# A change to a kernel

A Trainium2 kernel in raw Bass. Each change is traced through the code before it is run; then its result is given, and at the end why.

## The inputs

From the reference program:

~~~python
D_MODEL = 1024
BATCH = 1
SEQ = 512
DEPTH = 1
CHUNK = 64
Q_BLOCK = 128
HEAD_DIM = 64
H_FOX = 8
H_CHK = 8
W_FOX = H_FOX * HEAD_DIM
W_CHK = H_CHK * HEAD_DIM
LEFT_CHUNKS = 8
MAX_REL = 128
N_REL = 2 * MAX_REL + 1
N_BRANCH = 2
D_FF = 4 * D_MODEL
EPS = 1e-6
NEG = -1e30
N_IN = 3 * W_FOX + H_FOX + 3 * W_CHK + N_BRANCH * D_MODEL
SPLITS = tuple(np.cumsum([W_FOX, W_FOX, W_FOX, H_FOX, W_CHK, W_CHK, W_CHK]).tolist())
DEPTH_2 = 2
N_EVEN = (DEPTH_2 + 1) // 2
N_ODD = DEPTH_2 // 2
DN_ALPHA = (2.0 * DEPTH_2) ** 0.25
DN_BETA = (8.0 * DEPTH_2) ** -0.25
LN_EPS = 1e-5
RMS_EPS = 1e-6
GLA_HEADS = 4
GLA_DK = 64
GLA_DV = 128
GLA_GATE_RANK = 16
GLA_TAU = 16.0
GLA_QK = GLA_HEADS * GLA_DK
GLA_V = GLA_HEADS * GLA_DV
GLA_SPLITS = (GLA_QK, GLA_QK, GLA_V, GLA_V, GLA_GATE_RANK)
GLA_IN = sum(GLA_SPLITS)
GLA_OFFSETS = tuple(int(o) for o in np.cumsum(GLA_SPLITS)[:-1])
RW_HEADS = 8
RW_N = 64
RW_W = RW_HEADS * RW_N
RW_DECAY_RANK = 64
RW_A_RANK = 64
RW_GATE_RANK = 160
def setup_inputs(seed=0):
    out = dict(first_inputs(seed))
    for name, value in second_inputs(seed + 1).items():
        if name != "x":
            out[name + "_2"] = value
    return out
def setup_inputs(seed=0):
    import zlib
    import numpy as np
    out = dict(_drawn_inputs(seed))
    spreads = {}
    factors = {'norm1': 7.732,
     'norm2': 3.188,
     'gla_gate_b_2': 7.721,
     'gla_norm_g_2': 8.0,
     'rwkv_w2_2': 2.979,
     'rwkv_a0_2': 8.0,
     'rwkv_k_k_2': 8.0,
     'rwkv_k_a_2': 8.0,
     'rwkv_r_k_2': 3.261,
     'rwkv_ln_g_2': 8.0,
     'rwkv_ln_b_2': 8.0,
     'mla_q_norm_g_2': 8.0,
     'mla_w_q_b_2': 3.131,
     'mla_kv_norm_g_2': 8.0}
    for name, (base, spread) in spreads.items():
        noise = np.random.default_rng([zlib.crc32(name.encode()), seed]).standard_normal(out[name].shape)
        drawn = base * np.exp(spread * noise) if base else spread * noise
        out[name] = __import__('jax').numpy.asarray(drawn.astype(out[name].dtype))
    for name, factor in factors.items():
        out[name] = (out[name] * factor).astype(out[name].dtype)
    return out
~~~

## The kernel

This version passes the check below. Parts that the changes do not touch are left out, as marked.

~~~python
import math
from contextlib import ExitStack
import numpy as np
import concourse.bass as bass
from concourse import mybir
F32 = mybir.dt.float32
F32R = mybir.dt.float32r
BF16 = mybir.dt.bfloat16
I32 = mybir.dt.int32
ACT = mybir.ActivationFunctionType
ALU = mybir.AluOpType
AX = mybir.AxisListType
# ... lines 13 to 16 left out
NT = T // P
# ... lines 18 to 22 left out
RNCH = T // RC
# ... lines 24 to 37 left out
    def __init__(self, eng, signal, before=0):
        self.eng, self.counter, self.before, self.n = eng, signal, before, 0
# ... lines 40 to 43 left out
class Core:
# ... lines 45 to 55 left out
    def sig(self, name):
        if name not in self.counters:
            self.counters[name] = Signal(self.ctx.enter_context(self.nc.semaphore(name)))
        return self.counters[name]
    def ended(self, **counts):
        for name, n in counts.items():
# ... lines 62 to 71 left out
def constants(core, A):
    nc, ctx = core.nc, core.ctx
    core.x = core.sb(ctx, "x", [P, KD, T])
    core.ident = core.sb(ctx, "ident", [P, P])
    core.ones = core.sb(ctx, "ones", [P, 32])
    core.mean_ones = core.sb(ctx, "mean_ones", [P, P])
    core.head_ones = core.sb(ctx, "head_ones", [P, P])
    core.centre = core.sb(ctx, "centre", [P, P])
    core.head_ident = core.sb(ctx, "head_ident", [P, HD])
    core.chunk_mask = core.sb(ctx, "chunk_mask", [P, P], BF16)
    core.tri = core.sb(ctx, "tri", [P, 2, P])
    core.in_chunk = core.sb(ctx, "in_chunk", [P, CPT, HD])
    core.scan_keep = core.sb(ctx, "scan_keep", [P, T])
    core.pick_pair_head = core.sb(ctx, "pick_pair_head", [P, 4, P])
    core.of_own_half = core.sb(ctx, "of_own_half", [P, HD])
# ... lines 87 to 97 left out
    places, at = [], 0
    for name, src in vectors:
# ... lines 100 to 102 left out
        places.append((name, src, at, n))
        at += n
    core.places, core.row_tiles = places, -(-at // P)
    core.vec = core.sb(ctx, "vec", [P, core.row_tiles * P])
    core.v = {name: core.vec[:, at:at + n] for name, _, at, n in places}
# ... lines 108 to 143 left out
    core.AH = core.sb(ctx, "act_hi", [P, KD, T], F32R)
    core.AL = core.sb(ctx, "act_lo", [P, KD, T], F32R)
class Span:
    def __init__(self, signal, n):
        self.sem, self.before = signal.sem, signal.base
        signal.base += n
    def at(self, n):
        return self.sem, n + self.before
# ... lines 152 to 165 left out
        self.pair, self.which = pair, which
# ... lines 167 to 195 left out
        load.before, self.users[room] = self.users.get(room), load
# ... lines 197 to 321 left out
EDGE = 4
# ... lines 323 to 328 left out
class Gemm:
    BANKS, FEW = 6, 2
    def __init__(self, core, ctx, jobs, norms=(), first_parts=9, slots=5, few_banks=None, bank=None, given=0, few_first=None,
                 pair=None, ahead=None, home=None):
        self.core, self.ctx, self.weights, self.jobs, self.early = core, ctx, core.weights, jobs, first_parts
# ... lines 334 to 346 left out
        while n < len(tiles):
            behind = next((name for name in norms if starts[name] == n + EDGE), None)
            ahead = next((name for name in norms if starts[name] == n), None)
            if behind or ahead:
                self.edges[behind or ahead, "tail" if behind else "head"] = len(self.subs)
                for h in range(2):
                    for i in range(EDGE):
                        group = 1 if behind else (EDGE, 2)[h] if i == 0 else 0 if i < (EDGE, 2)[h] else 1
# ... lines 355 to 363 left out
        few, before = False, {}
# ... lines 365 to 594 left out
    def __init__(self, core, g, jobs, norm, high_at, low_at, sums_at, made_at, extra, extra_free, splits, free=None,
                 high_free=None):
        self.core, self.g, self.w, self.norm, self.splits, self.free = core, g, core.weights, norm, splits, free
# ... lines 598 to 618 left out
        core, half, w = self.core, T // 2, self.w
# ... lines 620 to 639 left out
        before = None
# ... lines 641 to 724 left out
        for k, after in enumerate(self.splits):
# ... lines 726 to 764 left out
        for k, after in enumerate(self.splits):
# ... lines 766 to 826 left out
class Shift(Hook):
# ... lines 828 to 833 left out
    def vector_after(self, e, n):
        if n == self.behind:
# ... lines 836 to 843 left out
    def __init__(self, core, alpha=1.0, x_ready=always):
# ... lines 845 to 875 left out
class SevenRelu(ReluSquared):
    DVE_STEPS, DVE_TAKES = (0, 0), (0, 1)
    def __init__(self, core, tiles, *places):
        super().__init__(*places)
# ... lines 880 to 993 left out
    def __init__(self, core, src, high, low, after=(-1,) * KD):
        self.src, self.high, self.low, self.after = src, high, low, after
# ... lines 996 to 998 left out
        for k, after in enumerate(self.after):
# ... lines 1000 to 1002 left out
        for k, after in enumerate(self.after):
# ... lines 1004 to 1013 left out
        self.tile, self.func, self.after = tile, func, after
        self.done = Span(core.sig("through"), len(after))
    def scalar_after(self, e, n):
        for k, after in enumerate(self.after):
# ... lines 1018 to 1023 left out
        self.k, self.cols, self.h, self.after, self.before = k, cols, h, after, before
class Norm(Hook):
    RING, LATE_SQUARES, POOL_LOWS = T * 4, False, (1, 3, 5)
    def __init__(self, core, src, n, squares, high=None, low=None, in_place=True, g=None, b=None, eps=0.0, features=D,
                 spans=HALVES, level=(-1, -1), root=(0, 0), scale=(-1, -1), ready=None, readers=(), lane=0, free=None, free_bank=None):
        self.core, self.src, self.n, self.high, self.low, self.in_place = core, src, n, high, low, in_place
# ... lines 1030 to 1047 left out
        place = 0
        for i, q in enumerate(squares):
            q.n, width = i, q.cols.stop - q.cols.start
            place = -(-place // width) * width
            q.at = place % self.RING
            place += width
# ... lines 1054 to 1188 left out
class LayerNorm(Norm):
    LATE_SQUARES, POOL_LOWS = True, (1, 3)
    def __init__(self, core, mean=(0, 0), centre=(-1, -1), **kinds):
# ... lines 1192 to 1197 left out
    def gpsimd(self, e):
# ... lines 1199 to 1205 left out
        for h, span in enumerate(HALVES):
            for i in range(EDGE - 1):
                e.wait_ge(*self.ready(EDGE + i, h))
                e.wait_ge(*self.totalled.at(EDGE - 1 + h * (EDGE - 1) + i))
                e.tensor_tensor(total[:, span], total[:, span], self.src(EDGE + i)[:, span], ALU.add)\
# ... lines 1211 to 1236 left out
    def tensor(self, e, a, b):
        for h, span in enumerate(HALVES):
            if a <= self.mean_before[h] < b:
                out = self.core.stat_bank[h][:, 0:T // 2]
                e.wait_ge(*self.totalled.at(self.totals[h]))
                e.matmul(out, self.core.mean_ones[:, :], self.core.norm_total[:, span], start=True, stop=False)
                e.wait_ge(*self.ready(self.n - 1, h))
                e.matmul(out, self.core.mean_ones[:, :], self.src(self.n - 1)[:, span], start=False, stop=True)\
# ... lines 1245 to 1258 left out
def norm_space(core, ctx, layer_norms=True, at=None, bank=None):
# ... lines 1260 to 1265 left out
    core.norm_squares = buffer("norm_squares", [P, Norm.RING])
    core.norm_stat = buffer("norm_stat", [P, 2, 3, P])
    if layer_norms:
        core.norm_total = buffer("norm_total", [P, T])
    else:
        core.norm_y = buffer("norm_y", [P, 4, T // 2])
    core.stat_bank = bank or [core.ps(ctx, f"norm_bank{n}", [P, T]) for n in range(2)]
# ... lines 1273 to 1276 left out
def behind(core, gemm, name, before, **kinds):
# ... lines 1278 to 1284 left out
def rms_between(core, g, name, before, g_vec, in_place):
    tail, head, a, b, kinds = behind(core, g, name, before, g=g_vec, in_place=in_place, eps=1e-6)
# ... lines 1287 to 1292 left out
def ln_between(core, g, name, before, layer, half):
    tail, head, a, b, kinds = behind(core, g, name, before, g=core.v[f"ln_g{layer}{half}"],
# ... lines 1295 to 1297 left out
    return LayerNorm(core, squares=squares, mean=(a + 1.5, head + 0.5), centre=(a, b), level=(a + 1, b),
                     root=(a + 4.0, head + 3.25), scale=([(b - 1, 0, 4, 2, 1), (b, 4, KD, 2, 0)], b), **kinds)
WINDOW = 2 * P
class Start(Hook):
    EARLY, LATE = (0, 1), (2, 3)
    def __init__(self, core, ctx, A, x_tok_at, scratch_at, bank):
        self.core, self.source, self.bank = core, A["x"][0].rearrange("(t p) d -> t p d", p=P), bank
# ... lines 1305 to 1313 left out
        self.loaded_g, self.loaded_rows = Span(core.sig("loaded_g"), 16), Span(core.sig("loaded_rows"), 16 * len(core.places))
# ... lines 1315 to 1328 left out
    def sync_first(self, e):
        core, weights = self.core, self.core.weights
# ... lines 1331 to 1336 left out
        for _, src, at, n in core.places:
# ... lines 1338 to 1340 left out
        core, g = self.core, self.gemm
# ... lines 1342 to 1346 left out
        core.n_ident = chain.n
# ... lines 1348 to 1350 left out
        core.n_masks = chain.n
    def tensor(self, e, a, b):
# ... lines 1353 to 1365 left out
        for place, t in enumerate(self.LATE, 1):
            if a <= place < b:
                self.turn(e, t)
        if a <= 3 < b:
            e.wait_ge(*self.kept_x.at(2 * NT))
            e.wait_ge(*self.loaded_rows.at(16 * len(self.core.places)))
# ... lines 1372 to 1452 left out
class PairAttention(Hook):
# ... lines 1454 to 1456 left out
    def __init__(self, core, bank, places, queries, keys, values, out, added, ready, before=None, apart=False, turn=2,
                 split=None):
        self.core, self.UNITS = core, len(places)
        self.PAIRS = self.UNITS // 8
        self.TURN, self.VALUES, self.OUT, self.RING = turn, turn + 1, turn + 2, turn + 1
        last, step = places[-1], places[-1] - places[-2]
        self.places = list(places) + [last + step * (n + 1) for n in range(self.OUT + 1)]
        self.queries, self.keys, self.values, self.out, self.added, self.ready = queries, keys, values, out, added, ready
        self.before, self.apart, self.split = before, apart, split
# ... lines 1466 to 1477 left out
    def steps_in(self, a, b):
        return [m for m in self.steps if a <= self.places[m] < b]
# ... lines 1480 to 1608 left out
def pair_attention_space(core, ctx, at=None):
# ... lines 1610 to 1614 left out
    core.pair_attention_space = ([tile[:, n, :] for tile in probs for n in range(tile.shape[1])], probs_T,
                                 core.sb(ctx, "far_min", [P, 4]), core.sb(ctx, "neg_max", [P, 4]), core.sb(ctx, "exp_sums", [P, 4]),
                                 core.sb(ctx, "inverse_sums", [P, 4]))
class WideMask(Hook):
    def __init__(self, core, ctx):
        self.core, self.tile = core, core.sb(ctx, "wide_mask", [P, T], BF16)
# ... lines 1621 to 1652 left out
class Forget(Hook):
    def __init__(self, core, ctx, fa, scratch_at, forget_bias, qs, ks):
        H = 8
        self.H, self.core, self.fa, self.qs, self.ks, self.forget_bias = H, core, fa, qs, ks, forget_bias
# ... lines 1657 to 1663 left out
    def place(self, g, n):
        self.g, self.n = g, n
    def wait(self, e):
        e.wait_ge(*self.row.at(16))
        e.wait_ge(*self.ones.at(1))
    def vector_after(self, e, n):
        z, steps = self.z[:, :], self.steps
        if n == self.n:
            e.wait_ge(*self.loaded.at(16))
            e.wait_ge(*self.g.act_of(self.g.subs[n]))
            e.memset(self.one[:, :], 1.0)
            e.tensor_scalar(z, self.fa[0:self.H, :], self.bias[:, 0:1], None, ALU.add).then_inc(steps.sem, 1)
            e.wait_ge(*steps.at(1))
            e.scalar_tensor_tensor(out=self.mag[:, :], in0=z, scalar=-1.0, in1=z, op0=ALU.mult, op1=ALU.max)\
             .then_inc(steps.sem, 1)
        if n == self.n + 2:
            e.wait_ge(*self.exps.at(2))
            e.scalar_tensor_tensor(out=self.log_f[:, :], in0=z, scalar=0.0, in1=self.soft[:, :], op0=ALU.min,
                                   op1=ALU.subtract).then_inc(steps.sem, 1)
            e.wait_ge(*steps.at(3))
            e.tensor_tensor_scan(self.cum[:, :], self.one[:, :], self.log_f[:, :], 0.0, ALU.mult, ALU.add)\
             .then_inc(steps.sem, 1)
            e.wait_ge(*steps.at(4))
            e.tensor_scalar(self.cum[:, :], self.cum[:, :], -1.0, None, ALU.mult).then_inc(steps.sem, 1)
    def scalar_after(self, e, n):
        if n == self.n + 1:
            e.wait_ge(*self.steps.at(2))
            e.activation(self.mag[:, :], self.mag[:, :], ACT.Exp, scale=-1.0).then_inc(self.exps.sem, 1)
            e.wait_ge(*self.exps.at(1))
            e.activation(self.soft[:, :], self.mag[:, :], ACT.Ln, bias=1.0).then_inc(self.exps.sem, 1)
    def gpsimd_first(self, e):
        e.dma_start(self.bias[:, :], self.forget_bias[0].rearrange("(h o) -> h o", o=1)).then_inc(self.loaded.sem, 16)
        e.memset(self.qs[HD:HD + 1, :, :], -1.0).then_inc(self.ones.sem, 1)
        e.wait_ge(*self.ones.at(1))
    def gpsimd(self, e):
        e.wait_ge(*self.steps.at(5))
        e.dma_start(self.ks[HD:HD + 1, :, :].rearrange("p h t -> p (h t)"), self.cum[:, :]).then_inc(self.row.sem, 16)
EXTENDED = MAX_REL * 2 + 1 + P - 1
class Relative(Hook):
    def __init__(self, core, ctx, rel_bias, scratch, near, window, extended_at):
        H = 8
        self.H, self.core, self.rel_bias, self.scratch, self.near, self.window = H, core, rel_bias, scratch, near, window
        self.ext = core.alias("rel_extended", [H, EXTENDED], F32, extended_at)
        self.far = core.sb(ctx, "rel_far", [P, H])
        self.loaded, self.extended = Span(core.sig("rel_loaded"), 16), Span(core.sig("rel_extended"), 1)
        self.stored, self.windows = Span(core.sig("rel_stored"), 16), Span(core.sig("rel_windows"), 32)
        self.made = Span(core.sig("rel_made"), 2)
    def wait(self, e):
        e.wait_ge(*self.made.at(2))
    def gpsimd_first(self, e):
        e.dma_start(self.ext[:, 0:2 * MAX_REL + 1], self.rel_bias[0]).then_inc(self.loaded.sem, 16)
    def gpsimd(self, e):
        H, last, ext, near = self.H, 2 * MAX_REL, self.ext, self.near
        e.wait_ge(*self.loaded.at(16))
        e.tensor_copy(ext[:, last + 1:EXTENDED], ext[:, last:last + 1].broadcast_to([H, EXTENDED - last - 1]))\
         .then_inc(self.extended.sem, 1)
        e.wait_ge(*self.extended.at(1))
        e.dma_start(self.scratch, ext[:, :]).then_inc(self.stored.sem, 16)
        e.wait_ge(*self.stored.at(16))
        e.dma_start(self.window[:, :, :], bass.AP(self.scratch.tensor, 1, [[1, P], [EXTENDED, H], [1, WINDOW]]))\
         .then_inc(self.windows.sem, 16)
        e.dma_start(self.far[:, :], bass.AP(self.scratch.tensor, last, [[0, P], [EXTENDED, H]]),
                    allow_slow_non_contiguous=True).then_inc(self.windows.sem, 16)
        e.wait_ge(*self.windows.at(32))
        e.tensor_tensor(near[:, :, :], spread(self.far[:, :], WINDOW, 2), self.window[:, :, ::-1], ALU.subtract)\
         .then_inc(self.made.sem, 1)
        e.wait_ge(*self.made.at(1))
        e.tensor_tensor(near[:, :, WINDOW - P:WINDOW], near[:, :, WINDOW - P:WINDOW],
                        spread(self.core.chunk_mask[:, :], H), ALU.add).then_inc(self.made.sem, 1)
class Rope(Hook):
    STEPS = 12
    def __init__(self, core, ctx, A, scratch_at, first):
        self.core, self.first, self.tiles = core, first, []
        self.positions, self.freq = A["positions_2"], A["rope_freq"]
        self.pos = core.alias("rope_pos", [P, T], I32, scratch_at)
        self.turns, self.over, self.angle, self.shifted = (
            core.alias(f"rope_{s}", [P, T], F32, scratch_at + (n + 1) * T * 4)
            for n, s in enumerate(("turns", "over", "angle", "shifted")))
        self.cosine, self.sine = (core.sb(ctx, f"rope_{s}", [P, T]) for s in ("cos", "sin"))
        self.rate, self.sign = core.sb(ctx, "rope_rate", [P, 1]), core.sb(ctx, "rope_sign", [P, 1])
        self.parity = core.alias("rope_parity", [P, HD], F32, scratch_at + 5 * T * 4)
        self.loaded, self.marked = Span(core.sig("rope_loaded"), 32), Span(core.sig("rope_marked"), 2)
        self.made, self.table = Span(core.sig("rope_made"), self.STEPS + 1), Span(core.sig("rope_table"), 2)
    def add(self, x, swapped, there, behind, places, scale=1.0, part=slice(0, P)):
        n = len(self.tiles)
        counts = [Span(self.core.sig("rope_swapped"), 32), Span(self.core.sig("rope_turned"), 3 if behind is not None else 3 * NT),
                  Span(self.core.sig("rope_placed"), 16 * len(places))]
        self.tiles.append((x, swapped, there, behind, places, scale, counts, part))
        return n
    def add_again(self, x, places):
        self.again = x, places, Span(self.core.sig("rope_again"), 16 * len(places))
    def wait(self, e, n):
        e.wait_ge(*self.tiles[n][6][2].at(16 * len(self.tiles[n][4])))
    def wait_again(self, e):
        e.wait_ge(*self.again[2].at(16 * len(self.again[1])))
    def swap(self, e, n):
        x, swapped, there, _, _, _, (swaps, _, _), part = self.tiles[n]
        e.wait_ge(*there)
        for two in range(2):
            e.dma_start(swapped[part.start + two:part.stop:2, :], x[part.start + 1 - two:part.stop:2, :]).then_inc(swaps.sem, 16)
    def place(self, e, n):
        x, _, _, behind, places, _, (_, turned, placed), _ = self.tiles[n]
        e.wait_ge(*turned.at(3 if behind is not None else 3 * NT))
        for rows, dst in places:
            e.dma_start(dst, x[rows, :]).then_inc(placed.sem, 16)
    def turn(self, e, n):
        x, swapped, _, _, _, _, (swaps, turned, _), _ = self.tiles[n]
        e.wait_ge(*self.table.at(2))
        e.wait_ge(*swaps.at(32))
        quarters = [slice(t * P, (t + 1) * P) for t in range(NT)]
        for q in quarters:
            e.tensor_tensor(swapped[:, q], swapped[:, q], self.sine[:, q], ALU.mult).then_inc(turned.sem, 1)
            e.tensor_tensor(x[:, q], x[:, q], self.cosine[:, q], ALU.mult).then_inc(turned.sem, 1)
        e.wait_ge(*turned.at(2 * NT))
        for q in quarters:
            e.tensor_tensor(x[:, q], x[:, q], swapped[:, q], ALU.add).then_inc(turned.sem, 1)
    def load(self, e):
        e.dma_start(self.pos[:, :], self.positions[0].partition_broadcast(P)).then_inc(self.loaded.sem, 16)
        e.dma_start(self.rate[:, :], self.freq).then_inc(self.loaded.sem, 16)
        e.memset(self.parity[:, :], 1.0).then_inc(self.marked.sem, 1)
        e.wait_ge(*self.marked.at(1))
        e.affine_select(out=self.parity[:, :], in_=self.parity[:, :], compare_op=ALU.not_equal, fill=-1.0, base=0,
# ... lines 1786 to 1797 stand in the diff
            self.place(e, n)
    def vector_after(self, e, n):
        step = n - self.first
        if 0 <= step <= self.STEPS:
            self.table_step(e, step)
        for x, swapped, there, behind, _, scale, (swaps, turned, _), part in self.tiles:
            if n == behind:
                x, swapped = x[part, :], swapped[part, :]
                e.wait_ge(*there)
                e.wait_ge(*self.table.at(2))
                e.wait_ge(*swaps.at(32))
                e.scalar_tensor_tensor(out=swapped, in0=swapped, scalar=scale, in1=self.sine[part, :], op0=ALU.mult,
                                       op1=ALU.mult).then_inc(turned.sem, 1)
                e.scalar_tensor_tensor(out=x, in0=x, scalar=scale, in1=self.cosine[part, :], op0=ALU.mult, op1=ALU.mult)\
                 .then_inc(turned.sem, 1)
                e.wait_ge(*turned.at(2))
                e.tensor_tensor(x, x, swapped, ALU.add).then_inc(turned.sem, 1)
    def table_step(self, e, step):
        ts, stt = e.tensor_scalar, e.scalar_tensor_tensor
        angle, turns, shifted, over = (x[:, :] for x in (self.angle, self.turns, self.shifted, self.over))
        if step == 0:
            e.wait_ge(*self.loaded.at(32))
            ins = e.tensor_copy(angle, self.pos[:, :])
        else:
            e.wait_ge(*self.made.at(step))
        if step == 1:
            ins = ts(angle, angle, self.rate[:, 0:1], None, ALU.mult)
        elif step == 2:
            ins = ts(turns, angle, 1.0 / (2 * np.pi), ROUND, ALU.mult, ALU.add)
        elif step == 3:
            ins = ts(turns, turns, -ROUND, None, ALU.add)
        elif 4 <= step <= 6:
            ins = stt(out=angle, in0=turns, scalar=-TWO_PI[step - 4], in1=angle, op0=ALU.mult, op1=ALU.add)
        elif step == 7:
            ins = ts(shifted, angle, np.pi / 2, None, ALU.add)
        elif step == 8:
            ins = ts(over, shifted, np.pi, None, ALU.is_gt)
        elif step == 9:
            ins = stt(out=shifted, in0=over, scalar=-2 * np.pi, in1=shifted, op0=ALU.mult, op1=ALU.add)
        elif step == 10:
            ins = ts(angle, angle, PI_IN, -PI_IN, ALU.min, ALU.max)
        elif step == 11:
            ins = ts(shifted, shifted, PI_IN, -PI_IN, ALU.min, ALU.max)
        elif step == 12:
            e.wait_ge(*self.marked.at(2))
            ins = e.tensor_reduce(self.sign[:, 0:1], self.parity[:, :], AX.X, ALU.min)
        ins.then_inc(self.made.sem, 1)
    def scalar_after(self, e, n):
        if n == self.first + self.STEPS + 1:
            e.wait_ge(*self.made.at(self.STEPS + 1))
            e.activation(self.cosine[:, :], self.shifted[:, :], ACT.Sin).then_inc(self.table.sem, 1)
            e.activation(self.sine[:, :], self.angle[:, :], ACT.Sin, scale=self.sign[:, 0:1]).then_inc(self.table.sem, 1)
class RopeLoad(Hook):
    def __init__(self, rope, free):
        self.rope, self.free = rope, free
    def gpsimd(self, e):
        e.wait_ge(*self.free)
        self.rope.load(e)
class RopeFirst(Hook):
    def __init__(self, rope):
        self.rope = rope
    def gpsimd(self, e):
        self.rope.swap(e, 0)
class Results:
    def __init__(self, signal, names):
        self.counter, self.names = signal, list(names)
        self.index = {name: n + 1 for n, name in enumerate(self.names)}
        assert len(self.index) == len(self.names)
        self.marked = 0
    def mark(self, instruction, name):
        assert self.names[self.marked] == name, (self.names[self.marked], name)
        self.marked += 1
        instruction.then_inc(self.counter.sem, 1)
    def at(self, name, it=0, ahead=0):
        return self.counter.at(it * len(self.names) + (ahead * len(self.names) + self.index[name]))
    def before(self, it):
        return self.counter.at(it * len(self.names))
class Named(Span):
    def __init__(self, signal, names):
        super().__init__(signal, len(names))
# ... lines 1878 to 1885 left out
class Gla(Hook):
    STEP, SPACING = 9.0, 2.5
    def __init__(self, core, ctx, A, first, at, tiles, bank):
        self.core, self.first, self.bank = core, first, bank
# ... lines 1890 to 1925 left out
    def now(self, a, b, place):
        return a <= self.first + place < b
# ... lines 1928 to 2159 left out
class FirstPair(Hook):
# ... lines 2161 to 2167 left out
        self.core, self.rw, self.first, self.gla = core, rw, first, gla
# ... lines 2169 to 2173 left out
        core.recurrent_at = hid_at
        core.recurrent = decay, rate, gate, _ = [core.alias(f"rw_{s}", [P, 4, T], F32, hid_at + n * 4 * T * 4)
                                                 for n, s in enumerate(("decay", "rate", "gate", "spare"))]
# ... lines 2177 to 2193 left out
    def now(self, a, b, place):
        return a <= self.first + place < b
# ... lines 2196 to 2214 left out
    def tensor(self, e, a, b):
        core, pe = self.core, self.pe
# ... lines 2217 to 2225 left out
        for place, (name, free, bank) in zip(self.RATES, rates):
            if self.now(a, b, place):
# ... lines 2228 to 2268 left out
    def scalar(self, e, a, b):
# ... lines 2270 to 2279 left out
        for place, (name, bank, dst, bias) in zip(self.SIGMOIDS, sigmoids):
            if self.now(a, b, place):
# ... lines 2282 to 2987 left out
class States(Hook):
# ... lines 2989 to 2991 left out
    def __init__(self, core, o, y, q, G, S, gate, squares, stat, early, bank):
        self.core, self.o, self.y, self.q, self.G, self.S, self.gate = core, o, y, q, G, S, gate
        self.squares, self.stat, self.early = squares, stat, early
        self.step_bank, self.y_banks, self.stat_bank, self.root_bank = bank[3], bank[4:6], bank[6], bank[7]
        places = [(self.step_at(n), 0, f"S{n}") for n in range(1, RNCH)]
        for kind, (name, at) in enumerate((("centre", self.CENTRE), ("var", self.VAR), ("root", self.ROOT))):
            places += [(at[t], 1 + kind, f"{name}{t}") for t in range(NT)]
        fin = lambda t: [f"{s}{t}" for s in ("yr", "yg", "out")]
        level = lambda t: [f"var{t}", f"inverse{t}"]
        self.pe = Named(core.sig("rws_pe"), [f"{s}{n}" for _, _, name in sorted(places) for s, n in
# ... lines 3002 to 3202 left out
def plan(core, A):
# ... lines 3204 to 3245 left out
    for layer, mixed in enumerate(("even_w_out_2", "mla_w_out_2")):
# ... lines 3247 to 3265 left out
        if layer == 0:
# ... lines 3267 to 3269 left out
            for quad in range(4):
                if quad < 2:
                    jobs[f"v{quad}"] = TokenJob(w, f"v{quad}", 2, lambda k, n=quad: [
                        (i, 1, 0, T, kv_b[:, i, 8 * n:8 * n + 8, HD:2 * HD]) for i in range(2)])
                if quad:
                    add(f"qr{quad}", 1, 6, heads(q_b, 6, quad, HD, ROPE))
                add(f"kn{quad}", 2, 2, heads(kv_b, 2, 2 * quad, 0, HD, 2), group=2)
                if quad == 0:
                    add(f"qr{quad}", 1, 6, heads(q_b, 6, quad, HD, ROPE))
                add(f"qn{quad}", 2, 6, heads(q_b, 6, 2 * quad, 0, HD))
CHUNKS = [(0, 6), (6, 8), (14, 8)]
RW_ORDER = (4, 0, 12, 5, 1, 6, 2, 7, 3, 8, 9, 10, 11, 13)
def first_attentions(core, ctx, A, scratch, o, o_at, wide, wide_at):
# ... lines 3283 to 3288 left out
    core.ahead = tuple(core.alias(f"ahead_{s}", [P, KD * P], F32R, ahead_at + n * KD * P * 4) for n, s in enumerate(("hi", "lo")))
    pair_attention_space(core, ctx)
    core.causal_mask = core.sb(ctx, "causal_mask", [P, T], BF16)
# ... lines 3292 to 3311 left out
    forget.place(g, g.last_sub(J["fa"], 0).n)
# ... lines 3313 to 3337 left out
def mix_and_ffn(core, ctx, A, o, o_at, wide, wide_at):
# ... lines 3339 to 3385 left out
    shift.behind = g.start_of(J["gla_v"])
# ... lines 3387 to 3392 left out
    core.first_pair = FirstPair(core, ctx, A, wide, hid_at, wide_at + 15 * T * 4, gate_at + T * 4, gla.last_at, g.start_of(J["rw"]), gla, bank[2:8])
    core.first_pair.g = g
# ... lines 3395 to 3401 left out
    def __init__(self, core, layer, tmp, hid_hi, hid_lo, mixed, token_end=None):
        J = core.jobs
        self.core, self.layer = core, layer
# ... lines 3405 to 3438 left out
def even_out_to_end(core, ctx, A, o, o_at, out):
# ... lines 3440 to 3444 left out
    norm_space(core, ctx, at=norm_at, bank=bank[6:8])
# ... lines 3446 to 3461 left out
    v = core.alias("mla_v", [P, NT, 2 * T], F32, values_at)
    k_pe = core.alias("mla_k_pe", [P, T], F32, norm_at + 7 * size)
    qr, swapped = (core.alias(f"mla_{s}", [P, 2, T], F32, act_at + (n * KD + 6) * size) for n, s in
                   enumerate(("qr", "swapped")))
    pair_attention_space(core, ctx, (o_at + 6 * size, norm_at, norm_at + 2 * size))
    act = operand_of(core.AH, core.AL)
    end = TokenEnd(core, ctx, A, out, values_at, norm_at + 4 * size)
    odd = SwigluFfn(core, 1, tmp, hid_hi, hid_lo, ["mix1"], token_end=end)
    def normed(e, s, k):
        ffn.second_norm.wait(e, s, k)
    def x_placed(e, s, k):
        if s.u == 0:
            ffn.second_norm.wait_placed(e)
    def kv_normed(e, s, k):
        kv_norm.wait(e, s, k)
    def q_normed(e, s, k):
        q_norm.wait(e, s, k)
    for name, epilogue in (("kv", Keep(tile_of(o, 6))), ("q", Keep(tile_of(o)))):
        J[name].bind(act, normed, epilogue)
    turning = slice(HD, HD + ROPE)
    J["k_pe"].keep_weights(core, ctx)
    J["k_pe"].bind(lambda s, k: core.x[:, k, :], lambda e, s, k: ffn.second_norm.wait_placed(e), KeepSum(k_pe[turning, :], HD))
    for n in range(2):
        J[f"v{n}"].bind(operand_of(kv_hi, kv_lo), kv_normed, Keep(lambda u, n=n: v[:, u, n * T:(n + 1) * T]))
    scale = -(HD + ROPE) ** -0.5
    for quad in range(4):
        J[f"kn{quad}"].bind(operand_of(kv_hi, kv_lo), always, KeepHeads(lambda h, quad=quad: ks[:, quad % 2, h, :]))
        J[f"qr{quad}"].bind(act, q_normed, Keep(lambda u, quad=quad: qr[:, quad % 2, :]))
        J[f"qn{quad}"].bind(act, always, KeepHeads(lambda h, quad=quad: qs[:, quad % 2, h, :], scale=scale))
    names = ffn.names + ["kv", "q", "k_pe"]
    names += ["v0", "kn0", "qr0", "qn0", "v1", "qr1", "kn1", "qn1", "qr2", "kn2", "qn2", "qr3", "kn3", "qn3"]
    split = MixSplit(core, tile_of(o), tile_of(core.AH), tile_of(core.AL), SPLIT_STEPS, core.weights.used.at(J["qn3"].parts[-1].g + 1))
    J["mix1"].bind(act, split.ready, Residual(core, DN_ALPHA, x_placed))
    g = Gemm(core, ctx, [J[name] for name in names + odd.names], norms=("up00", "kv", "up10"), few_banks=J["v1"], bank=bank, given=8,
             few_first=J["mix0a"], pair=J["mix1"])
    states.g = g
    ffn.norms(g, "kv")
    end.place(g, core.stat_bank, J["down11"], J["last0"], (J["last0"], J["last1"]), g.made.at(g.last_sub(J["up12"], 15).made))
    head, v0 = g.edges["kv", "head"], g.start_of(J["v0"])
    kv_norm = Norm(core, tile_of(o, 6), 2, [Square(k, WHOLE, 0, head + 4 + k, head + 7) for k in range(2)],
                   tile_of(kv_hi), tile_of(kv_lo), g=core.v["kv_g"], eps=1e-6, features=MLA_KV, spans=(WHOLE,),
                   level=(head + 6,), root=(head + 9,), scale=(head + 8,), readers=(v0,),
                   ready=lambda k, h: J["kv"].epilogue.there(g, g.sub_of(J["kv"], k, 1)))
    there = [g.last_sub(J["q"], k).n for k in range(6)]
    q_norm = Norm(core, tile_of(o), 6, [Square(k, WHOLE, 0, there[k], there[min(k | 3, 5)] + 1.5) for k in range(6)],
                  tile_of(core.AH), tile_of(core.AL), g=core.v["q_g"], eps=1e-6, features=MLA_Q, spans=(WHOLE,),
                  level=(v0 - 1,), root=(v0 + 3,), scale=(v0 + 2,), readers=(g.start_of(J["qr0"]),), lane=1,
                  free=kv_norm.summed.at(2), free_bank=kv_norm.inverted.at(1),
                  ready=lambda k, h: J["q"].epilogue.there(g, g.sub_of(J["q"], k, 1)))
    odd.norms(g, None)
    rope = Rope(core, ctx, A, values_at, g.start_of(J["up00"]) + 4)
    wide_mask = WideMask(core, ctx)
    splits = [g.start_of(J["down00"]) + 2 + k for k in range(4)]
    extra = norm_at + 14 * KD * P, tmp_at + size
    even_seven = SevenProducts(core, g, [J["up01"], J["up02"]], ffn.first_norm, core.wide_at, o_at, norm_at, norm_at + 8 * KD * P,
                               extra, [ffn.first_norm.hi.at(2 * KD), g.act_of(g.last_sub(J["up00"], 10))], splits, high_free=rope.table.at(2))
    rope.add(k_pe, swapped[:, 1, :], g.dve_of(g.last_sub(J["k_pe"], 0)), v0 + 3,
             [(turning, ks[turning, 0, h, :]) for h in range(4)], scale, turning)
    rope.add_again(k_pe, [(turning, ks[turning, 1, h, :]) for h in range(4)])
    for quad in range(4):
        sub = g.last_sub(J[f"qr{quad}"], 0)
        rope.add(qr[:, quad % 2, :], swapped[:, quad % 2, :], g.act_of(sub), None if quad else sub.n + 1,
                 [(slice(32 * h, 32 * h + 32), qs[HD:HD + ROPE, quad % 2, h, :]) for h in range(4)])
    def ready(e, n):
        if n % 8 == 0:
            e.wait_ge(*g.act_of(g.last_sub(J[f"qn{n // 16}"], n // 8 % 2)))
        if n % 16 == 0:
            if n == 0:
                wide_mask.wait(e)
                rope.wait(e, 0)
            elif n == 16:
                rope.wait_again(e)
            rope.wait(e, n // 16 + 1)
    def causal(head, keys):
        return wide_mask.tile[:, T - keys:T]
    def of_quad(tensor):
        return lambda head: tensor[0:HD + ROPE, head // 4 % 2, head % 4, :]
    places = []
    for quad in range(4):
        span = [(g.last_sub(J[f"qn{quad}"], 1).n, 4.1)] if quad else []
# ... lines 3542 to 3548 stand in the diff
                        lambda kt, head: v[:, kt, HD * head:HD * head + HD], tile_of(o), causal, ready, turn=3, split=split)
    split.attention = mla
    splits = [g.start_of(J["down10"]) + 2 + k for k in range(4)]
    odd_seven = SevenProducts(core, g, [J["up11"], J["up12"]], odd.first_norm, core.wide_at, o_at, norm_at, norm_at + 8 * KD * P,
                              (norm_at + 14 * KD * P, tmp_at + size), [g.dve_of(g.last_sub(J["up10"], 11))], splits)
    g.late = range(g.start_of(J["v1"]), g.start_of(J["mix1"]))
    g.run(wide_mask, states, RopeLoad(rope, states.dve.of("lo3")), ffn.first_norm, even_seven, ffn.second_norm, kv_norm, RopeFirst(rope), q_norm, rope, mla,
          odd.first_norm, odd_seven, end)
    core.stage_no += 1
SPLIT_STEPS = (51, 52, 53, 54, 55, 57)
LAST_PLACES = [0.5, 0.7, 0.9] + [1.03 + 0.11 * n for n in range(13)]
def places_over(span, n, behind):
    total, found = sum(t for _, t in span) - behind, []
    for i in range(n):
        left = behind + (i + 0.5) / n * total
        for sub, t in span:
            if left < t:
                found.append(sub + left / t)
                break
            left -= t
    return found
class TokenResidual(Epilogue):
    ACT_TAKES = (0, 0)
    def __init__(self, token_end, half):
        self.token_end, self.half = token_end, half
    def scalar(self, e, g, s):
        return
    def vector(self, e, g, s):
        x = self.token_end.rows(s.u, self.half)
        e.wait_ge(*g.finished(s))
        e.wait_ge(*self.token_end.kept.at(2 * s.u + self.half + 1))
        e.tensor_tensor(x, x, s.acc, ALU.add).then_inc(g.dve.sem, 1)
class TokenEnd(Hook):
    def __init__(self, core, ctx, A, out, x_at, rows_at):
        self.core, self.out = core, out[0].rearrange("(t p) d -> t p d", p=P)
        self.sources = A["ln_g_2"][1, 1], A["ln_b_2"][1, 1]
        self.x = core.alias("end_x", [P, NT, D], F32, x_at)
        self.g_rows, self.b_rows = (core.alias(f"end_{s}", [P, D], F32, rows_at + n * D * 4) for n, s in enumerate("gb"))
        self.stats, self.moments = core.sb(ctx, "end_stats", [P, NT, 2, 6]), core.sb(ctx, "end_moments", [P, NT, 2])
        self.level, self.inverse, self.root = (core.sb(ctx, f"end_{s}", [P, NT]) for s in ("level", "inverse", "root"))
        self.loaded, self.stored = Span(core.sig("end_loaded"), 32), Span(core.sig("end_stored"), 16 * 2 * NT)
        self.turned, self.kept = Span(core.sig("end_turned"), 2 * NT), Span(core.sig("end_kept"), 2 * NT)
        self.counted, self.gathered = Span(core.sig("end_counted"), 2 * NT), Span(core.sig("end_gathered"), NT)
        self.levelled, self.inverted = Span(core.sig("end_levelled"), NT), Span(core.sig("end_inverted"), NT)
        self.rooted = Span(core.sig("end_rooted"), NT)
        self.centred, self.done = Span(core.sig("end_centred"), 2 * NT), Span(core.sig("end_done"), 2 * NT)
    def place(self, g, bank, before, beside, last, rows_free):
        self.g, self.bank, self.before, self.rows_free = g, bank, before, rows_free
        self.turn_at = g.start_of(beside) + 2.0
        self.subs = [[g.last_sub(job, t) for job in last] for t in range(NT)]
    def rows(self, t, half):
        return self.x[:, t, half * T:(half + 1) * T]
    def gpsimd(self, e):
        e.wait_ge(*self.rows_free)
        for dst, src in zip((self.g_rows, self.b_rows), self.sources):
            e.dma_start(dst[:, :], src.partition_broadcast(P)).then_inc(self.loaded.sem, 16)
    def tensor(self, e, a, b):
        for t in range(NT):
            if a <= self.turn_at + t / 2 < b:
                if t == 0:
                    e.wait_ge(*self.g.dve_of(self.g.last_sub(self.before, KD - 1)))
                    e.wait_ge(*self.rows_free)
                for half in range(2):
                    if t:
                        e.wait_ge(*self.kept.at(2 * t + half - 1))
                    for k in range(4):
                        last = e.transpose(self.bank[half][:, k * P:(k + 1) * P],
                                           self.core.x[:, 4 * half + k, t * P:(t + 1) * P], self.core.ident[:, :])
                    last.then_inc(self.turned.sem, 1)
    def scalar(self, e, a, b):
        for t in range(NT):
            if a <= self.turn_at + t / 2 < b:
                for half in range(2):
                    e.wait_ge(*self.turned.at(2 * t + half + 1))
                    e.activation(self.rows(t, half), self.bank[half][:, :], ACT.Copy).then_inc(self.kept.sem, 1)
    def scalar_after(self, e, m):
        for t in range(NT):
            if m == self.subs[t][1].n:
                e.wait_ge(*self.inverted.at(t + 1))
                e.activation(self.root[:, t:t + 1], self.inverse[:, t:t + 1], ACT.Sqrt).then_inc(self.rooted.sem, 1)
# ... lines 3629 to 3668 left out
        core.wide, core.wide_at = wide, wide_at
# ... lines 3670 to 3678 left out
        core.leading = operand_of(core.AH, core.AL)
# ... lines 3680 to 3691 left out
        core = Core(nc, ctx)
        scratch = nc.dram_tensor("rel_scratch", (8, EXTENDED), F32, kind="Internal").ap()
        core.weights, core.jobs, core.free_wide = Weights(core, ctx), {}, ExitStack()
# ... lines 3695 to 3715 left out
~~~

## The check

Each version is built for the chip and then run in the instruction-level simulator with its race detector on. The run must end, and the outputs must be finite and agree with the reference within bounds. A version can fail by a data race, a semaphore race, a deadlock, NaN or inf, wrong values, a read of memory that it has not written, or a refusal by the build. The simulator fills memory that was never written with NaN and refuses most reads of bytes that still belong to an earlier tile.

## Change 1, to the kernel above

~~~diff
--- before.py
+++ after.py
@@ -1786,12 +1786,12 @@
                         pattern=[[-2, HD]], channel_multiplier=1).then_inc(self.marked.sem, 1)
         e.wait_ge(*self.marked.at(2))
     def gpsimd(self, e):
+        self.swap(e, 1)
         self.place(e, 0)
-        self.swap(e, 1)
+        self.place(e, 1)
         x, places, placed = self.again
         for rows, dst in places:
             e.dma_start(dst, x[rows, :]).then_inc(placed.sem, 16)
-        self.place(e, 1)
         for n in range(2, len(self.tiles)):
             self.swap(e, n)
             self.turn(e, n)
@@ -3542,7 +3542,7 @@
         if quad < 3:
             rotary, keys, plain = (g.start_of(J[f"{s}{quad + 1}"]) for s in ("qr", "kn", "qn"))
             span += [(rotary, 4.1), (keys, 1.4), (keys + 1, 1.4), (plain, 4.1)]
-            places += places_over(span, 16, 2.0)
+            places += places_over(span, 16, 2.0 if quad else 3.4)
         else:
             places += [span[0][0] + place for place in LAST_PLACES]
     mla = PairAttention(core, bank[2:8], places, of_quad(qs), of_quad(ks),
~~~

### Trace

1. The diff, hunk by hunk.
 - `Rope.gpsimd`: the order becomes `swap(1)`, `place(0)`, `place(1)`, again, then the loop. It was `place(0)`, `swap(1)`, again, `place(1)`. Touched: `k_pe`, `qr[:, 0]`, `swapped[:, 0]`, `ks`, `qs`; Rope's semaphores `rope_swapped`, `rope_turned`, `rope_placed`, `rope_again`.
 - `places_over(span, 16, 2.0 if quad else 3.4)`: only quad 0's sixteen attention places move.

2. Span values. Tile 0 is `k_pe` and tile 1 is `qr` of quad 0. `rope_swapped`: tile 0 waits 32, tile 1 waits 64. `rope_turned`: both have a `behind`, so 3 and 6. `rope_placed`: four DMAs each, so 64 and 128. `rope_again` is a semaphore of its own, 64. No base depends on issue order. Tile 0's swap is still issued first, by `RopeFirst`, an earlier hook in the `g.run` list.

3. Can the Pool queue block for ever? `swap(1)` waits `g.act_of(sub)` for `qr0`, which needs matmuls on q_norm's outputs. `place(0)` fills `ks[turning, 0]`, which is first waited for in `ready` at n = 0, placed after `qr1` begins. `qr0` precedes that in `names`. The vector turn of tile 0 at `v0 + 3` waits for swap 0, already issued. Tile 1's turn, at `sub.n + 1`, waits for `swap(1)`, which no longer has anything of Rope before it. `place(1)` needs `turned` 6. No printed cycle results.

4. Data of the moved DMAs. `swap(1)` reads `qr[:, 0]` behind `e.wait_ge(*there)` and writes `swapped[:, 0]`; tile 0 uses `swapped[:, 1]`, so the halves are disjoint. `place(0)` and the again block read `k_pe` after `turned` 3, met by the final add. `place(1)` reads `qr[:, 0]` after 6. The destinations are `ks[..., 0]`, `qs[..., 0]` and `ks[..., 1]`: disjoint, so again and `place(1)` may swap order. `qr2` reuses `qr[:, 0]`, but TensorE passes `rope.wait(e, 1)` at n = 0 before `qr2`.

5. Does `swap(1)` disturb tile 0's wait for `rope_swapped` 32? Previously `place(0)` waited `turned` 3 first, so the vector wait had passed before `swap(1)` was issued. Now only the ACT epilogue of `qr0` stands before it. Nothing printed makes that epilogue follow the `v0 + 3` turn. q_norm's scale is given as `v0 + 2`, and its body is left out. On paper, 16 from swap 0 and 16 from swap 1 could fill 32; the Trainium skill's DMA page warns that two DMAs in flight sharing one semaphore can do this. The hazard is real in form.

6. How near is it? Swap 0 is issued after `k_pe`. `swap(1)` comes only after q_norm's Pool work, the `v0` and `kn0` subs and `qr0`'s epilogue. Early mixing needs one swap-0 DMA still unfinished after all of that. The code that passes also shares a counter this way: `place(1)` does not wait for `place(0)`'s DMAs to land, and TensorE's `rope.wait(e, 0)` for 64 is not ordered against `place(1)`'s increments. That wait is followed at once by the wait for 128, so it is weaker as a precedent: no data access lies between the two. It does show that the checker accepts later same-queue increments beside a lower wait. The step stays open as the main risk.

7. Places by hand. Quad 0's span is 4.1 + 1.4 + 1.4 + 4.1 = 11.0. With 3.4 behind, the total is 7.6. n = 0: 3.4 + 0.2375 = 3.6375, in `qr1` at 0.887 (was 0.556). n = 8: 3.4 + 4.0375 = 7.4375, in `qn1` at (7.4375 − 6.9) / 4.1 = 0.131. n = 15: 10.7625, at 0.942 (was 0.932). Sixteen places result, still ascending.

8. Quad 1 begins at `plain + 1` with 2.0 behind: total 13.1, first 2.409, so `plain + 1.588`. This is above `plain + 0.942`, so the list stays ordered. `kn2` and `qn2` overwrite half 0 of `ks` and `qs` only after `plain + 2`; TensorE completes matmuls in program order, so the sixteen score steps finish before those jobs' matmuls. The later start gives the Pool DMAs more time before n = 0. `LAST_PLACES` and `SPLIT_STEPS` do not move.

9. Weighing. The riskiest new access is the vector read of `swapped` for `k_pe` behind `e.wait_ge(*swaps.at(32))`. In the expected schedule swap 0's two DMAs alone meet it, long before `swap(1)` is issued, but the removed ordering leaves a semaphore race possible. Everything else closes. The forecast is a pass, with a semaphore race as the alternative.

Verdict before the run: it passes the check (chance of passing: 58 in 100).

### Result

The version failed with a semaphore race.

~~~text
SemaphoreRace: Pool (I-13096) increments semaphore 221:rope_swapped from 32 to 48 and is not ordered after DVE (I-23853)'s wait for it >= 32, which can be met by Pool (I-13087) (incremented it to 16), Pool (I-13088) (incremented it to 32) and also by Pool (I-13088) (incremented it to 32) and this update: on hardware the wait may pass after either.
~~~

## Trying a fix

Step 5 found it: Pool I-13096 is a `swap(1)` DMA taking `rope_swapped` from 32 to 48; DVE I-23853 is tile 0's `swaps.at(32)` wait; I-13087 and I-13088 are swap 0. Waiting for tile 0's `turned` 3 before `swap(1)` restores the order.

~~~diff
--- before.py
+++ after.py
@@ -1787,4 +1787,5 @@
         e.wait_ge(*self.marked.at(2))
     def gpsimd(self, e):
+        e.wait_ge(*self.tiles[0][6][1].at(3))
         self.swap(e, 1)
         self.place(e, 0)
~~~

DVE raises `rope_turned` to 3 only after its wait for `rope_swapped` 32, so `swap(1)` now follows that wait. `place(0)` made Pool pass this same wait first before the change, so no new cycle is likely, and no count or space changes. The swap still precedes the placing DMAs. What remains is the moved `place(1)` beside TensorE's wait for 64 on `rope_placed`; its earlier issue and the later attention places make a second race less likely. Chance of passing: 86 in 100.

The patched version failed with a semaphore race.

~~~text
SemaphoreRace: PE (I-17293) waits for semaphore $223 rope_placed >= 64, which can be met by Pool (I-13100) (incremented it to 16), Pool (I-13101) (incremented it to 32), Pool (I-13102) (incremented it to 48), Pool (I-13103) (incremented it to 64) and also by Pool (I-13105) (incremented it to 80), Pool (I-13106) (incremented it to 96), Pool (I-13107) (incremented it to 112), Pool (I-13108) (incremented it to 128): on hardware the wait may pass after either.
~~~

### A second try, on top of the first

The `rope_swapped` fault is gone; the run shows one it hid. PE I-17293 is `rope.wait(e, 0)` for 64. Pool I-13100 to I-13103 are the DMAs of `place(0)`, 16 to 64, and I-13105 to I-13108 those of `place(1)`, 80 to 128. A mixture of both can fill 64. The change set this off by moving `swap(1)` ahead of `place(0)`. Before, `swap(1)` followed `place(0)` on one queue, and `place(1)` waited for a turn that needed the swap complete, so its increments likely counted as following those of `place(0)`. Now the swap vouches for nothing, and `turned` 6 does not cover those DMAs. Each `place` must follow the preceding tile's counted increments. A wait inside `place` gives this for every tile.

~~~diff
--- before.py
+++ after.py
@@ -1763,4 +1763,6 @@
             e.dma_start(swapped[part.start + two:part.stop:2, :], x[part.start + 1 - two:part.stop:2, :]).then_inc(swaps.sem, 16)
     def place(self, e, n):
+        if n:
+            self.wait(e, n - 1)
         x, _, _, behind, places, _, (_, turned, placed), _ = self.tiles[n]
         e.wait_ge(*turned.at(3 if behind is not None else 3 * NT))
~~~

Pool now waits for `rope_placed` 64 before `place(1)`, so increments 80 to 128 come after the four that PE's wait counts. Later tiles get the same order at 128, 192 and 256. Each wait names DMAs that Pool has already issued, so it cannot block for ever, and no count or space changes. A further hidden fault, likely in the moved attention places, is the remaining risk. Chance of passing: 88 in 100.

The patched version passed the check.

The pass confirms the two orders together; the first was run alone and met the second race, while the second was not run without the first. The first wait cures the data hazard. The second serves only the check, and it over-orders: it also binds tiles 2 to 4, whose placing DMAs neither message names. `rope.wait(e, 1)` follows the wait for 64 at once, so dropping the lower wait should also serve, though that was not run. "Must follow" is too strong, because increments ordered after the wait itself are safe too. `swap(1)` can no longer be issued before tile 0's turn ends, nor `place(1)` before the DMAs of `place(0)` have landed. The first try's "less likely" took distance in time for order.

## Why change 1 failed

An increment that a wait does not count is safe if it is ordered after that wait, or after the increments that the wait counted. The first message names the first part, and the Trainium skill's DMA page gives the ground: DMAs may finish in any order, and DMAs in flight sharing one semaphore can meet a wait early. It reports stale data on trn2 from this pattern, so a chip could read stale rows of `swapped` here. This kernel was not run on a chip.

Before the change, the wait for `turned` 3 inside `place(0)` protected the first wait. It is met by DVE instructions that come after DVE's own wait.

The second fault falls under the same rule, but its harm differs. TensorE's lower wait on the placing DMAs is followed at once by one that needs those of both tiles, so no printed data access rests on the lower one alone.

The trace in hindsight. Step 5 found the first fault. Step 6 kept it open as the main risk but discounted it, and step 9 still forecast a pass. Both weighed the long gap before `swap(1)` as if it were order, though a likely schedule orders nothing. Tracing back from `e.wait_ge(*there)` in `swap` shows no printed wait on `turned`, while the removed position had `place(0)`'s wait for 3.

Step 6 also inferred that the checker "accepts later same-queue increments beside a lower wait", from the shared `rope_placed` in the passing kernel. Both messages refute that rule, the second on `rope_placed` itself. The step was right that no data access lies between the two waits, but the check judges the wait. It did not ask whether moving `swap(1)` ahead of `place(0)` removed an order that the passing kernel had. Its premise that `place(1)` does not wait for the DMAs of `place(0)` overlooked that `swap(1)`, issued behind them on the same queue, had to complete before `turned` 6; that this ordered the increments is inferred. Step 9's "Everything else closes" is false, because the race on `rope_placed` was still open.



In step 7 the old place for n = 15 is 0.931, not 0.932; nothing depends on it.

To carry over. When a DMA is moved ahead of a wait or of other DMAs, check what that position ordered on each semaphore involved. If two transfers share a counter, and the second's increments are not proved to follow either the lower wait or the increments that it counts, forecast a semaphore race however wide the gap in time.
